# A change to a kernel

A Trainium2 kernel in Tile. Each change is traced through the code before it is run; then its result is given, and at the end why.

## The inputs

From the reference program:

~~~python
D_MODEL = 1024
BATCH = 1
SEQ = 256
DEPTH = 2
LRU_WIDTH = D_MODEL // 2
LRU_HEADS = 8
LRU_HEAD_DIM = LRU_WIDTH // LRU_HEADS
CONV_WIDTH = 4
LRU_C = 8.0
RWKV_WIDTH = D_MODEL // 2
RWKV_HEAD_DIM = 64
RWKV_HEADS = RWKV_WIDTH // RWKV_HEAD_DIM
DECAY_LORA = 64
AAA_LORA = 64
GATE_LORA = 128
RWKV_IN = 3 * RWKV_WIDTH + DECAY_LORA + AAA_LORA + GATE_LORA
EVEN_IN = 2 * LRU_WIDTH + RWKV_IN
GN_EPS = 64e-5
DIFF_HEAD_DIM = 64
DIFF_HEADS = D_MODEL // (2 * DIFF_HEAD_DIM)
DIFF_V_DIM = 2 * DIFF_HEAD_DIM
QKV_DIM = 2 * DIFF_HEADS * 2 * DIFF_HEAD_DIM + DIFF_HEADS * DIFF_V_DIM
ROPE_DIM = DIFF_HEAD_DIM // 4
ROPE_THETA = 500000.0
Q_BLOCK = 128
FFN_DIM = 2816
N_EXPERTS = 8
TOP_K = 2
EXPERT_DIM = 3584
RMS_EPS = 1e-6
kernel_name = 'hybrid_rglru_rwkv7_diffattn_moe'
F32 = jnp.float32
~~~

The reference program's inputs, by name, type and shape:

~~~text
x: float32 [1, 256, 1024]
positions: int32 [1, 256]
e_ln_mix: float32 [1, 1024]
e_w_in: float32 [1, 1024, 2816]
e_conv_w: float32 [1, 4, 512]
e_conv_b: float32 [1, 512]
e_gate_a_w: float32 [1, 8, 64, 64]
e_gate_a_b: float32 [1, 512]
e_gate_x_w: float32 [1, 8, 64, 64]
e_gate_x_b: float32 [1, 512]
e_lru_lambda: float32 [1, 512]
e_shift_mu: float32 [1, 1792]
e_w0: float32 [1, 512]
e_w2: float32 [1, 64, 512]
e_a0: float32 [1, 512]
e_a2: float32 [1, 64, 512]
e_g2: float32 [1, 128, 512]
e_k_k: float32 [1, 512]
e_k_a: float32 [1, 512]
e_r_k: float32 [1, 8, 64]
e_gn_w: float32 [1, 512]
e_gn_b: float32 [1, 512]
e_w_out: float32 [1, 1024, 1024]
e_ln_ffn: float32 [1, 1024]
e_ffn_gate: float32 [1, 1024, 2816]
e_ffn_up: float32 [1, 1024, 2816]
e_ffn_down: float32 [1, 2816, 1024]
o_ln_mix: float32 [1, 1024]
o_w_qkv: float32 [1, 1024, 3072]
o_q_norm: float32 [1, 64]
o_k_norm: float32 [1, 64]
o_lambda_q1: float32 [1, 64]
o_lambda_k1: float32 [1, 64]
o_lambda_q2: float32 [1, 64]
o_lambda_k2: float32 [1, 64]
o_subln: float32 [1, 128]
o_w_o: float32 [1, 1024, 1024]
o_ln_ffn: float32 [1, 1024]
o_router: float32 [1, 1024, 8]
o_moe_gate: float32 [1, 8, 1024, 3584]
o_moe_up: float32 [1, 8, 1024, 3584]
o_moe_down: float32 [1, 8, 3584, 1024]
~~~

## The kernel

This version passes the check below. Parts that the changes do not touch are left out, as marked.

~~~python
import itertools
import math
from contextlib import ExitStack
import numpy as np
import concourse.bass as bass
import concourse.bacc as bacc
import concourse.tile as tile
from concourse import mybir
from concourse.bass_utils import run_bass_kernel_spmd
F32 = mybir.dt.float32
F32R = mybir.dt.float32r
I32 = mybir.dt.int32
U8 = mybir.dt.uint8
AF = mybir.ActivationFunctionType
ALU = mybir.AluOpType
AX = mybir.AxisListType
PSUM = bass.MemoryType.PSUM
D = 1024
T = 256
NE = 8
FFN = 2816
ED = 3584
LAMBDA_INIT = 0.8 - 0.6 * math.exp(-0.3)
RMS_EPS = 1e-6
GN_EPS = 64e-5
C_DECAY = math.exp(-0.5)
NEG = -1.0e30
CAP = 96
CAPS = (96, 96, 96, 96, 96, 64, 64, 64)
BATCHES = ((0,), (5, 1), (2, 6), (3, 4), (7,))
UNITS = (256, 256, 256, 128)
NR3 = 2
PC = {}
# ... lines 34 to 39 left out
NPC = _n
CF = {"ident": (0, 128), "blk2": (128, 2), "iota8": (130, 8), "freq": (138, 8), "su": (146, 128),
      "ones": (274, 128), "blk": (402, 128), "iota": (530, 128), "caus": (658, 256), "id32": (914, 32)}
NCF = 946
NCF0 = 146
LEVELS = (1, 2, 4, 8, 16)
NCI = 256 + 32 * len(LEVELS)
# ... lines 47 to 50 left out
    def put(name, v):
        a, w = CF[name]
        cf[:, a:a + w] = v
# ... lines 54 to 73 left out
PLAN = "hhhhhhhhhhhhhhhhhhhhhhhhaahhhhhhaahaahhaaahhhhahhhbbbahhabhhhhhhbhaa0hb0h0h0hhhhfbhcbbfhfbfb0fhfcfhfchhhhb0ffffhhchbcb1111hcfcc1fgchhfffchf1hhccgcgg1hdgdf0ddddggfddgdfc2222gg2dd22ddd333ggff333f3ggggooooonoooN"
PLAN2 = "qqqqqqqqqQQQkkkQQqkqkqqQQ0QQQ0QQqQ1QQQQ1QK0v22QqqkKqqqqQk13KvKv2vvvVKK3vv4w45K3vV654VwyyxyozoV75V6vwVxV67VV7xVzozo"
K_ORDER = (0, 2, 1, 3, 4, 6, 5, 7)
NWARM = 8
def body(tc, I, out, stop=None):
    nc = tc.nc
    V, S, G, PE = nc.vector, nc.scalar, nc.gpsimd, nc.tensor
    with ExitStack() as ctx:
        def pool(st, name, bufs, **k):
            return st.enter_context(tc.tile_pool(name=name, bufs=bufs, reuse_waits="tile", **k))
# ... lines 84 to 87 left out
        xr = resid.tile([128, 2, D], F32, name="x")
        for t in range(2):
            nc.sync.dma_start(xr[:, t, :], I["x"][:, t, :])
        cf = consts.tile([128, NCF], F32, name="cf")
        pc = consts.tile([128, NPC], F32, name="pc")
        ci = consts.tile([128, NCI], U8, name="ci")
        nc.sync.dma_start(cf[:, :NCF0], I["cf"][:, :NCF0])
        def C(name):
            a, w = CF[name]
            return cf[:, a:a + w]
        def P(name, i=None):
            a, w = PC[name]
            return pc[:, a:a + w] if i is None else pc[:, a + i:a + i + 1]
        ident = C("ident")
        def split(hi, lo, src, E=V):
            S.activation(hi, src, AF.Copy)
            E.tensor_tensor(lo, src, hi.bitcast(F32), op=ALU.subtract)
        wps = [pool(ctx, "wp", 3)] * 3
        nw = [0]
        def load(src, n=2048):
            pl, tag = raws[nraw[0] % len(raws)]
            raw = pl.tile([128, 2048], F32, name="raw", tag=tag)
            nraw[0] += 1
            nc.sync.dma_start(raw[:, :n], src)
            return raw
        def hi_lo():
            pl = wps[nw[0] % len(wps)]
            nw[0] += 1
            w = pl.tile([128, 2, 1024], F32R, name="w")
            return w[:, 0], w[:, 1]
        def wsplit(raw, i):
            hi, lo = hi_lo()
            split(hi, lo, raw[:, i * 1024:(i + 1) * 1024])
            return hi, lo
        def wtile(src, parts, n=2048):
            raw = load(src, n)
            return [wsplit(raw, i) for i in range(parts)]
        class Stream:
            def __init__(self, srcs):
                self.srcs, self.raws, self.used = iter(srcs), [], 0
            def load_to(self, n):
                while len(self.raws) < n:
                    self.raws.append(load(next(self.srcs)))
            def next(self):
                self.used += 1
                self.load_to(self.used)
                return self.raws[self.used - 1]
        def mm(o, l, r, start=True, stop=True):
            PE.matmul(o, l, r, start=start, stop=stop, skip_group_check=True)
        def mm3(o, lh, rh, start, stop):
            mm(o, lh[0], rh[0], start, False)
            mm(o, lh[0], rh[1], False, False)
            mm(o, lh[1], rh[0], False, stop)
        def mm6(prods, start, stop):
            for n, (o, l, r) in enumerate(prods):
                mm(o, l[0], r[0], start and all(o is not q[0] for q in prods[:n]), False)
                mm(o, l[1], r[0], False, False)
            for n, (o, l, r) in enumerate(prods):
                mm(o, l[0], r[1], False, stop and all(o is not q[0] for q in prods[n + 1:]))
        def rsqrt_steps(pl, x, n, name):
            y = pl.tile([128, n], I32, name=name + "y")
            t = pl.tile([128, n], F32, name=name + "t")
# ... lines 150 to 159 left out
        def result_of(g):
            while True:
                try:
                    next(g)
                except StopIteration as r:
                    return r.value
        def rsqrt(*a):
            return result_of(rsqrt_steps(*a))
        def x_part(hT, ps, tag, h, gain, ks=None):
            for k in (range(4 * h, 4 * h + 4, 2) if ks is None else ks):
                p = ps.tile([128, 2, T], F32, name=tag)
# ... lines 171 to 184 left out
        def sq_part(ss, h, junk):
            for t in range(2):
                S.activation(junk, xr[:, t, h * 512:(h + 1) * 512], AF.Square, accum_out=ss[:, h, t:t + 1])
        def rstd_steps(pl, ss, name):
            V.tensor_tensor(ss[:, 0, :], ss[:, 0, :], ss[:, 1, :], op=ALU.add)
            yield
            V.tensor_scalar(ss[:, 0, :], ss[:, 0, :], 1.0 / D, RMS_EPS, op0=ALU.mult, op1=ALU.add)
            yield
            return (yield from rsqrt_steps(pl, ss[:, 0, :], 2, name))
        def rstd(*a):
            return result_of(rstd_steps(*a))
        def add_half(acc, h):
            w = slice(h * 512, (h + 1) * 512)
            for t in range(2):
                V.tensor_tensor(xr[:, t, w], acc[t], xr[:, t, w], op=ALU.add)
        def tok_steps(acc, aT, ks, wt, start, stop):
            for n, k in enumerate(ks):
                hi, lo = wt[n // 2]
                w = slice((n % 2) * 512, (n % 2 + 1) * 512)
                for t in range(2):
                    tt = slice(t * 128, (t + 1) * 128)
                    mm3(acc[t], (aT[0][:, k, tt], aT[1][:, k, tt]), (hi[:, w], lo[:, w]),
                        start and n == 0, stop and n == len(ks) - 1)
                yield
        def tok_mm(*a):
            run(tok_steps(*a))
        def run(g):
            for _ in g:
                pass
        def seq(*gens):
            for g in gens:
                yield from g
        def together(*gens):
            gens = list(gens)
            while gens:
                gens = [g for g in gens if next(g, g) is not g]
        def dump():
            nc.sync.dma_start(out.rearrange("(t p) d -> p t d", p=128), xr)
        hTp = pool(ctx, "hT", 1)
        def new_hT():
            return (hTp.tile([128, 8, T], F32R, name="hThi"), hTp.tile([128, 8, T], F32R, name="hTlo"))
        ssp = pool(ctx, "ssp", 2)
        with ExitStack() as st:
# ... lines 228 to 233 left out
            dp = one.tile([128, 72], F32, name="dp")
            _d = [0]
            def dcol(n):
                a = _d[0]
                _d[0] += n
                return dp[:, a:a + n]
            def affine(name, n, a, b=0.0):
                c = dcol(n)
                V.tensor_scalar(c, P(name), a, b, op0=ALU.mult, op1=ALU.add)
                return c
            start = ExitStack()
            start.enter_context(tc.manual_schedule())
            raw0 = raws[0][0].tile([128, 2048], F32, name="raw")
# ... lines 247 to 251 left out
            with tc.tile_pool(name="m_n", bufs=1) as tp:
                ss = ssp.tile([128, 2, 2], F32, name="ss")
                junk = tp.tile([128, 2, 512], F32, name="junk")
                xn = tp.tile([128, 2, D], F32, name="xn")
                rs = [None, None]
                def norm0(t):
                    S.activation(junk[:, 0], xr[:, t, :512], AF.Square, accum_out=ss[:, 0, t:t + 1])
                    V.scalar_tensor_tensor(junk[:, 1], xr[:, t, 512:], 1.0, xr[:, t, 512:], op0=ALU.mult,
                                           op1=ALU.mult, accum_out=ss[:, 1, t:t + 1])
                    yield
                    s = ss[:, 0, t:t + 1]
                    V.tensor_tensor(s, s, ss[:, 1, t:t + 1], op=ALU.add)
                    yield
                    V.tensor_scalar(s, s, 1.0 / D, RMS_EPS, op0=ALU.mult, op1=ALU.add)
                    yield
                    rs[t] = yield from rsqrt_steps(ssp, s, 1, f"rs{t}")
                p = psw.tile([128, 128], F32, name="pw")
# ... lines 269 to 281 left out
                pk = [(psc if k % 2 else pse).tile([128, 2, T], F32, name="pc" if k % 2 else "pe") for k in range(4)]
# ... lines 283 to 304 left out
            def load_w(i):
                wq[i] = wtile(I["w_in"][i], 2)
            def proj(i):
                if i // 2 not in wq:
                    load_w(i // 2)
                hi, lo = wq[i // 2][i % 2]
                p = psw.tile([128, T], F32, name="pw")
                for k in range(8):
                    w = slice(k * 128, (k + 1) * 128)
                    mm3(p, (hi[:, w], lo[:, w]), (hT[0][:, k, :], hT[1][:, k, :]), k == 0, k == 7)
                    if k in (2, 5):
                        yield
                yield
                return p
            wq[0] = wt0
            wq[1] = wt1
            lora = one.tile([128, 3, 512], F32, name="lora")
            nc.sync.dma_start(lora, I["lora"])
            nc.sync.dma_start(cf[:, NCF0:], I["cf"][:, NCF0:])
            with tc.tile_pool(name="m_ci", bufs=1) as tp:
                ci32 = tp.tile([128, NCI], I32, name="ci32")
# ... lines 326 to 332 left out
            zero = one.tile([128, 128], F32, name="zero")
            V.memset(zero, 0.0)
            def shifted(dst, p, i):
                S.activation(dst, p, AF.Copy, scale=omu[:, i:i + 1])
                V.scalar_tensor_tensor(dst[:, 1:], p[:, :T - 1], P("mu", i), dst[:, 1:],
                                       op0=ALU.mult, op1=ALU.add)
# ... lines 339 to 342 left out
            for i in range(4):
                t_ = ab.tile([128, 2, 2, 2, 2, 128], F32, name=f"AB{i}")
                G.memset(t_, 0.0)
                ABs.append(t_)
                t_ = ab.tile([128, 4, 128], F32, name=f"G{i}")
                G.memset(t_, 0.0)
                Gs.append(t_)
            for i in range(2):
                t_ = ab.tile([128, len(LEVELS), 4, 32], F32, name=f"X{i}")
# ... lines 352 to 354 left out
                t_ = ab.tile([64, 4, 64], F32, name=f"R64{i}")
# ... lines 356 to 371 left out
            wa = one.tile([128, T], F32, name="wa")
            xg = one.tile([128, T], F32, name="xg")
            def low_rank():
                p = [psw.tile([128, T], F32, name="pw") for _ in range(2)]
# ... lines 376 to 391 left out
            gw = one.tile([128, 2, 4, 128], F32, name="gw")
            yT = (one.tile([128, 8, T], F32R, name="yThi"), one.tile([128, 8, T], F32R, name="yTlo"))
            osb = one.tile([128, 2, 8, 64], F32, name="osb")
            mask = ci[:, 0:256][:, None, :].to_broadcast([128, 2, 256])
            st_ = [{} for _ in range(4)]
            def elem(hp):
                d = st_[hp]
                cs = slice(hp * 128, (hp + 1) * 128)
                k0 = wk.tile([128, T], F32, name="k0")
                shifted(k0, (yield from proj(2 + 3 * hp)), 6 + hp)
                r0 = wk.tile([128, T], F32, name="r0")
                shifted(r0, (yield from proj(3 + 3 * hp)), 2 + hp)
                v0 = wk.tile([128, T], F32, name="v0")
                shifted(v0, (yield from proj(4 + 3 * hp)), 10 + hp)
                pd = pse.tile([128, 2, T], F32, name="pe")
                mm(pd[:, 0, :], lora[:, 0, cs], wa)
                mm(pd[:, 1, :], lora[:, 1, cs], wa)
                ta = wk.tile([128, T], F32, name="ta", bufs=1)
                w = wk.tile([128, T], F32, name="tmp")
# ... lines 411 to 414 left out
                Wc = wk.tile([128, 2, 129], F32, name="Wc", bufs=1)
                Wi = wk.tile([128, 2, 128], F32, name="Wi", bufs=1)
                mid = wk.tile([128, 3], F32, name="mid", bufs=4)
# ... lines 418 to 426 left out
                sq = wk.tile([128, T], F32, name="tmp")
                S.activation(sq, k0, AF.Square, scale=P("k_k", hp))
                pn = pse.tile([128, 2, T], F32, name="pe")
# ... lines 430 to 432 left out
                kss = wk.tile([128, 4], F32, name="kss")
                V.tensor_scalar(kss, pn[:, 0, 0:4], 1e-24, None, op0=ALU.max)
                rn = rsqrt(wk, kss, 4, "kn")
                rnb = wk.tile([128, 4, 64], F32, name="rnb", bufs=1)
                S.activation(rnb, rn[:, :, None].to_broadcast([128, 4, 64]), AF.Copy)
                pn = pse.tile([128, 2, T], F32, name="pe")
# ... lines 439 to 441 left out
                kk = wk.tile([128, 2, 128], F32, name="kk", bufs=1)
# ... lines 443 to 445 left out
                ar = wk.tile([128, 2, 2, 128], F32, name="ar", bufs=4)
                V.scalar_tensor_tensor(ar[:, 0], kk, -1.0, Wc[:, :, 0:128], op0=ALU.mult, op1=ALU.mult)
                V.tensor_tensor(ar[:, 1], r0.rearrange("p (a b) -> p a b", a=2), Wc[:, :, 1:], op=ALU.mult)
                bw = wk.tile([128, 2, 128], F32, name="bw")
# ... lines 450 to 452 left out
                tk = wk.tile([128, T], F32, name="tmp")
                S.activation(tk, ta, AF.Identity, scale=kah[:, hp:hp + 1], bias=okah[:, hp:hp + 1])
                V.tensor_tensor(k0, k0, tk, op=ALU.mult)
                kw = wk.tile([128, 2, 128], F32, name="kw")
                V.tensor_tensor(kw, k0.rearrange("p (a b) -> p a b", a=2), Wi, op=ALU.mult)
                yield
                qb = wk.tile([128, T], F32, name="tmp")
                V.scalar_tensor_tensor(qb, r0, P("r_k", hp), k0, op0=ALU.mult, op1=ALU.mult)
                pb = pse.tile([128, 2, T], F32, name="pe")
                mm(pb[:, 0, :], C("blk"), qb)
                b_ = one.tile([128, T], F32, name=f"bon{hp}")
# ... lines 464 to 466 left out
            def ptile(hp):
                return psi[hp % 2].tile([128, 4, 128], F32, name="pi")
            def ctile():
                return psc.tile([128, 4, 128], F32, name="pc")
            def scores(hp):
                d = st_[hp]
                bw, kw, ar, v0 = d["bw"], d["kw"], d["ar"], d["v0"]
                AB = ABs[hp]
# ... lines 475 to 487 left out
                tok = ab.tile([128, 4, 128], F32, name="tok", bufs=4)
# ... lines 489 to 491 left out
            def inverse(hp):
# ... lines 493 to 495 left out
                def blk(i, n=32):
                    return slice(i * n, (i + 1) * n)
                def AT(c, rows, cols):
                    return ABs[hp][rows, 0, c // 2, c % 2, 0, cols]
                def blocks_mm(lhs, rhs):
                    p = ptile(hp)
                    for c in range(4):
                        for i in range(4):
                            mm(p[blk(i), c, 0:32], lhs(c, blk(i)), rhs(c, blk(i)))
                    return p[:, :, 0:32]
                R = None
                for n in range(nl):
                    Xp = blocks_mm(lambda c, b: AT(c, b, b), lambda c, b: id32[b] if n == 0 else R[b, c, :])
                    om = ci[:, 256 + 32 * n:288 + 32 * n][:, None, :].to_broadcast([128, 4, 32])
                    X = Xs[q][:, n]
# ... lines 511 to 514 left out
                    else:
                        Rp = blocks_mm(lambda c, b: Gm[b, c, :], lambda c, b: X[b, c, :])
                        R = wk.tile([128, 4, 32], F32, name=f"R{q}", bufs=1)
                        S.activation(R, Rp, AF.Copy)
                    Gm = wk.tile([128, 4, 32], F32, name=f"Gm{q}", bufs=1)
# ... lines 520 to 529 left out
                X = wk.tile([128, 4, 32], F32, name=f"R{q}", bufs=1)
# ... lines 531 to 546 left out
                X = wk.tile([128, 4, 64], F32, name=f"X64{q}", bufs=1)
# ... lines 548 to 554 left out
            def chain(hp):
                d = st_[hp]
                AB = ABs[hp]
                tok, ar, mid, Gf = d["tok"], d["ar"], d["mid"], Gs[hp]
                Sb = None
                for t in range(2):
# ... lines 561 to 567 left out
                    xs = wk.tile([128, 128], F32, name="xs", bufs=4)
# ... lines 569 to 574 left out
                    sa = wk.tile([128, 128], F32, name="sa", bufs=4)
# ... lines 576 to 578 left out
                    if t == 0:
                        mm(px[:, 2, :], tok[:, 3, :], vt, True, False)
                        mm(px[:, 2, :], tok[:, 2, :], sa, False, True)
                        Sb = wk.tile([128, 128], F32, name="Sb")
# ... lines 583 to 597 left out
            def gnorm(hp):
                o4 = osb[:, :, 2 * hp:2 * hp + 4, :]
                st8 = wk.tile([128, 2, 2, 4], F32, name="gst")
# ... lines 601 to 603 left out
                o2 = wk.tile([128, 2, 4, 64], F32, name="o2", bufs=1)
# ... lines 605 to 611 left out
                pg = pse.tile([128, 2, T], F32, name="pe")
# ... lines 613 to 616 left out
                pu = pse.tile([128, 2, T], F32, name="pe")
                for q in range(2):
                    mm(pu[:, q, :], lora[:, 2, (hp + q) * 128:(hp + q + 1) * 128], xg)
                for q in range(2):
                    hq = hp + q
                    y_ = wk.tile([128, T], F32, name="tmp")
# ... lines 623 to 626 left out
            hv_ = one.tile([128, 4, T], F32, name="hv")
            def lru(j):
                xc = wk.tile([128, T], F32, name="xc", bufs=1)
                tav = wk.tile([128, T], F32, name="tav", bufs=1)
                txv = wk.tile([128, T], F32, name="txv", bufs=1)
                av = wk.tile([128, T], F32, name="av", bufs=1)
# ... lines 633 to 638 left out
                pgt = psw.tile([128, 2, T], F32, name="pw")
# ... lines 640 to 645 left out
                a2 = wk.tile([128, T], F32, name="tmp2")
# ... lines 647 to 654 left out
            def lru_gate(*js):
              for j in js:
                p = yield from proj(18 + j)
                g2 = wk.tile([128, T], F32, name="tmp2")
                S.activation(g2, p, AF.Square)
                V.tensor_scalar(g2, g2, 0.044715, 1.0, op0=ALU.mult, op1=ALU.add)
                V.tensor_tensor(g2, g2, p, op=ALU.mult)
                S.activation(g2, g2, AF.Tanh, scale=math.sqrt(2.0 / math.pi))
                V.scalar_tensor_tensor(g2, g2, 1.0, p, op0=ALU.add, op1=ALU.mult)
                V.scalar_tensor_tensor(g2, g2, 0.5, hv_[:, j, :], op0=ALU.mult, op1=ALU.mult)
                split(yT[0][:, j, :], yT[1][:, j, :], g2)
                yield
            hT1 = new_hT()
            ss1 = ssp.tile([128, 2, 2], F32, name="ss")
            def out_half(kh):
                for h in range(2):
                    acc = [psw.tile([128, 512], F32, name="pw") for _ in range(2)]
                    yield from tok_steps(acc, yT, range(4 * kh, 4 * kh + 4), wtile(I["w_out"][2 * h + kh], 2), True, True)
                    add_half(acc, h)
                    if kh == 1:
                        x_part(hT1, pse, "pe", h, "ln1")
                        sq_part(ss1, h, wk.tile([128, 512], F32, name="o2", bufs=1))
            ch = [chain(hp) for hp in range(4)]
            def heads():
                yield from low_rank()
                wt1.append(wsplit(raw1, 1))
                for hp in range(4):
                    yield from elem(hp)
                    yield from scores(hp)
                    if hp == 0:
                        nc.sync.dma_start(gw, I["gates"])
            def tail(g, name):
                yield from g
            def norm_of(hp):
                gnorm(hp)
                yield
            over = set()
            todo = {"h": (heads(), ())}
            for hp in range(4):
                todo["abcd"[hp]] = tail(inverse(hp), f"i{hp}"), (f"h{hp}",) + ((f"i{hp - 2}",) if hp > 1 else ())
                todo["0123"[hp]] = tail(chain(hp), f"c{hp}"), (f"i{hp}",)
            todo["n"] = norm_of(0), ("c0", "c1")
            todo["f"] = seq(lru(0), lru(1), lru(2), lru(3)), ("h0",)
            todo["g"] = lru_gate(0, 1, 2, 3), ("l0",)
            todo["o"] = out_half(0), ("g3",)
            used = []
            def step(n):
                g, need = todo[n]
                if n == "g" and min(used.count("g") // 4, 3) > used.count("f") // 6 - 1:
                    return False
                if not over.issuperset(need):
                    return False
                if next(g, todo) is todo:
                    del todo[n]
                    return True
                used.append(n)
# ... lines 711 to 723 left out
            for n in PLAN:
                late_.append(n)
                k = 0
                while k < len(late_):
                    m = late_[k]
                    if m not in todo:
                        late_.pop(k)
                    elif m not in late_[:k] and step(m):
                        late_.pop(k)
                        k = 0
                    else:
                        k += 1
            while any(n not in "fgo" for n in todo):
                for n in list(todo):
                    if n in todo:
                        step(n)
            early.close()
# ... lines 741 to 745 left out
            for n in "fgo":
                while n in todo:
                    step(n)
            run(out_half(1))
# ... lines 750 to 754 left out
        def expert_weights():
            def rows(m, r, u):
                per = 8 if m == "m_gu" else 4
                e = ranks[r]
                for i in range(per * u, per * u + (per if UNITS[u] == 256 else per // 2)):
                    yield I[m][e, i] if isinstance(e, int) else I[m][bass.ds(e, 1), i].rearrange("e p n -> (e p) n")
            last = None
            for r in itertools.chain(*BATCHES):
# ... lines 763 to 772 left out
        def tables():
            rows = tabp.tile([128, 5, 64], F32, name="rows")
            nc.scalar.dma_start(rows, I["rows"].broadcast_to([128, 5, 64]))
            posi = tabp.tile([128, 2], I32, name="posi")
            nc.scalar.dma_start(posi, I["pos"])
            posf = tabp.tile([128, 2], F32, name="posf")
            V.tensor_copy(posf, posi)
            ang = tabp.tile([128, 2, 8], F32, name="ang")
            for t in range(2):
                V.tensor_scalar(ang[:, t, :], C("freq"), posf[:, t:t + 1], None, op0=ALU.mult)
            rk = tabp.tile([128, 2, 8], F32, name="rk")
            MAGIC = 12582912.0
# ... lines 785 to 792 left out
            sn = tabp.tile([128, 2, 8], F32, name="sn")
            cn = tabp.tile([128, 2, 8], F32, name="cn")
# ... lines 795 to 798 left out
            tab = tabp.tile([128, 2, 4, 2, 8], F32, name="tab")
# ... lines 800 to 804 left out
            dots = tabp.tile([128, 2], F32, name="dots")
            for n in range(2):
                jk = tabp.tile([128, 64], F32, name="jk")
# ... lines 808 to 810 left out
            nlam = tabp.tile([128, 1], F32, name="nlam")
            V.tensor_tensor(nlam, dots[:, 1:2], dots[:, 0:1], op=ALU.subtract)
            V.tensor_scalar(nlam, nlam, LAMBDA_INIT, None, op0=ALU.subtract)
            subg = tabp.tile([128, 1], F32, name="subg")
            V.tensor_scalar(subg, P("sub"), 1.0 - LAMBDA_INIT, None, op0=ALU.mult)
            rt = tabp.tile([128, 8, NE], F32, name="rt")
# ... lines 817 to 821 left out
        comb = rout.tile([128, 2, NE], F32, name="comb")
        slot = rout.tile([128, 3, NE], F32, name="slot")
        comb2 = rout.tile([128, 2, NE], F32, name="comb2")
        slot2 = rout.tile([128, 3, NE], F32, name="slot2")
        key = rout.tile([128, NE], F32, name="key")
        key8 = rout.tile([128, NE], F32, name="key8")
        rank = rout.tile([128, NE], mybir.dt.uint32, name="rank")
        perm = rout.tile([128, NE, NE], F32, name="perm")
        pjk = rout.tile([128, 3, NE, NE], F32, name="pjk")
        cmax = rout.tile([128, 2], F32, name="cmax")
        cint = rout.tile([128, 1], I32, name="cint")
        m8 = rout.tile([128, 2, 8], F32, name="m8")
        i8 = rout.tile([128, 2, 8], mybir.dt.uint32, name="i8")
        f8 = rout.tile([128, 2, 8], F32, name="f8")
        o12 = rout.tile([128, 2, 2, NE], F32, name="o12")
        sel = rout.tile([128, 2, NE], F32R, name="sel")
        cr = rout.tile([128, 2, 128], F32R, name="cr")
        ge = rout.tile([128, 2, 2], F32, name="ge")
        with ExitStack() as st:
# ... lines 841 to 846 left out
            pr = pst.tile([128, 2, T], F32, name="pt")
            for t in range(2):
                mm(pr[:, 0, t * 128:(t + 1) * 128], rs[:, t:t + 1].to_broadcast([128, 128]), ident)
            rb = one.tile([128, T], F32, name="rb")
            S.activation(rb, pr[:, 0, :], AF.Copy)
            rb2 = rb[:, None, :].to_broadcast([128, 2, T])
            fT = (one.tile([128, 22, T], F32R, name="fThi"), one.tile([128, 22, T], F32R, name="fTlo"))
            def up(src):
                wt = wtile(src, 2)
                p = ps.tile([128, 2, T], F32, name="pu")
                for a in range(2):
                    hi, lo = wt[a]
                    for k in range(8):
                        w = slice(k * 128, (k + 1) * 128)
                        mm3(p[:, a, :], (hi[:, w], lo[:, w]), (hT[0][:, k, :], hT[1][:, k, :]), k == 0, k == 7)
                return p
            def down(acc, h, c):
                if c < 5:
                    wt = wtile(I["f_down"][h, c], 2)
                else:
                    wt = wtile(I["f_dtail"][h], 1, 1024)
                tok_mm(acc, fT, range(4 * c, min(4 * c + 4, 22)), wt, c == 0, c == 5)
            acc = [psa.tile([128, 512], F32, name=f"acc{t}") for t in range(2)]
            for j in range(11):
                pg = up(I["f_gate"][j])
                pu = up(I["f_up"][j])
                g = wk.tile([128, 2, T], F32, name="g")
                u = wk.tile([128, 2, T], F32, name="u")
# ... lines 875 to 884 left out
            ss2 = ssp.tile([128, 2, 2], F32, name="ss")
            for h in range(2):
                if h == 1:
                    acc = [psa.tile([128, 512], F32, name=f"acc{t}") for t in range(2)]
                for c in range(0 if h else 5, 6):
                    down(acc, h, c)
                add_half(acc, h)
                x_part(hT, pst, "pt", h, "ln2")
                sq_part(ss2, h, wk.tile([128, 2, T], F32, name="u").rearrange("p a b -> p (a b)"))
        if stop == "ffn":
            return dump()
        with ExitStack() as st:
# ... lines 897 to 905 left out
            rs2 = ssp.tile([128, 2], F32, name="rs2")
            V.tensor_tensor(rs2, rs, rs, op=ALU.mult)
            V.tensor_scalar(rs2, rs2, 1.0 / 64, None, op0=ALU.mult)
            def qkv(j):
                pq = [psq.tile([128, 512], F32, name="pq") for _ in range(2)]
                for h in range(2):
                    yield from tok_steps(pq, hT, range(4 * h, 4 * h + 4), wtile(I["w_qkv"][2 * j + h], 2), h == 0, h == 1)
                return pq
            oT = (one.tile([128, 8, T], F32R, name="oThi"), one.tile([128, 8, T], F32R, name="oTlo"))
            qT = [one.tile([128, 8, T], F32, name="qT0")]
            qT.append(two.tile([128, 8, T], F32, name="qT1"))
            def late(n):
                return lp.tile([128, 512], F32, name=n)
            vs = two.tile([128, 2, D], F32, name="vs")
            caus = C("caus")
            def qk_in(hh, d):
                d["ss"] = ss = wk.tile([128, 2, 2, 8], F32, name="qss")
                d["qs"] = qs = raw5.tile([128, 2048], F32, name="raw").rearrange(
                    "p (q t g d) -> p q t g d", q=2, t=2, g=8)
                for q in range(2):
                    pq = yield from qkv(2 * q + hh)
                    for t in range(2):
                        sq = late("qsq").rearrange("p (g d) -> p g d", d=64)
                        S.activation(qs[:, q, t], pq[t].rearrange("p (g d) -> p g d", d=64), AF.Copy)
                        S.activation(sq, qs[:, q, t], AF.Square)
                        V.tensor_reduce(ss[:, q, t, :], sq, axis=AX.X, op=ALU.add)
                        yield
            def qk_fin(hh, d):
# ... lines 934 to 941 left out
                for t in range(2):
# ... lines 943 to 945 left out
                    m = wk.tile([128, 4, 2, 8, 8], F32, name="rm", bufs=1)
# ... lines 947 to 952 left out
                    for q in range(2):
                        p = pss.tile([128, 4, 128], F32, name="pt")
# ... lines 955 to 957 left out
                        S.activation(qT[q][:, 4 * hh:4 * hh + 4, t * 128:(t + 1) * 128], p, AF.Copy,
                                     scale=P("qg" if q == 0 else "kg"))
                        yield
            def v_in(hh):
                pq = yield from qkv(4 + hh)
                for t in range(2):
                    S.activation(vs[:, t, hh * 512:(hh + 1) * 512], pq[t], AF.Copy, scale=rs[:, t:t + 1])
                    yield
            cols = (slice(0, 128), slice(128, 384))
            aTs = [None] * 8
            def soft(h):
                mx = wk.tile([128, 4], F32, name="mx")
                sm = wk.tile([128, 4], F32, name="sm")
                s = wk.tile([128, 2, 384], F32, name="s")
                ps_ = [pss.tile([128, 384], F32, name="pt") for _ in range(2)]
# ... lines 973 to 997 left out
                pt = ps.tile([128, 4, 128], F32, name="pa")
                for b in range(3):
                    PE.transpose(pt[:, b, :], s[:, 0, b * 128:(b + 1) * 128], ident)
                aTs[h] = aT = wk.tile([128, 3, 128], F32, name="aT", bufs=6)
                S.activation(aT, pt[:, 0:3, :], AF.Copy)
                yield
            def weigh(h0):
                po = pso.tile([128, 2, 2, 128], F32, name="po")
# ... lines 1006 to 1015 left out
                ss = wk.tile([128, 2, 2], F32, name="oss")
# ... lines 1017 to 1022 left out
                p = ps.tile([128, 2, 2, 128], F32, name="pa")
# ... lines 1024 to 1033 left out
            def w_o(h, wt, kh, t, b0=0):
                tt = slice(t * 128, (t + 1) * 128)
                for b, (hi, lo) in enumerate(wt, b0):
                    k = 4 * kh + 2 * b
                    mm6([(acc[h][t], (oT[0][:, k + i, tt], oT[1][:, k + i, tt]),
                          (hi[:, i * 512:(i + 1) * 512], lo[:, i * 512:(i + 1) * 512])) for i in range(2)],
                        k == 0, k == 6)
            def added(h, t):
                w = slice(h * 512, (h + 1) * 512)
                V.tensor_tensor(xr[:, t, w], acc[h][t], xr[:, t, w], op=ALU.add)
            def turned(h, t):
                p = pss.tile([128, 4, 128], F32, name="pt")
                for k in range(4):
                    PE.transpose(p[:, k, :], xr[:, t, h * 512 + k * 128:h * 512 + (k + 1) * 128], ident)
                S.activation(rT[:, 4 * h:4 * h + 4, t * 128:(t + 1) * 128], p, AF.Copy)
            def logits(h, t):
                for k in range(4 * h, 4 * h + 4):
                    mm(pl[t][:, :NE], rT[:, k, t * 128:(t + 1) * 128], rt[:, k, :], k == 0, k == 7)
# ... lines 1052 to 1073 left out
            def squared(h, t):
                w = slice(h * 512, (h + 1) * 512)
                S.activation(late("qsq"), xr[:, t, w], AF.Square, accum_out=ss3[:, h, t:t + 1])
            def warm(n):
                p = ps.tile([128, 512], F32, name="pa")
                for _ in range(n):
                    mm(p, cr[:, 0, :], oT[0][:, 0:2, :])
            def stagger(gens):
                live = []
                for g in list(gens) + [None, None]:
                    if g is not None:
                        live.append(g)
                    live = [x for x in live if next(x, x) is not x]
                for g in live:
                    for _ in g:
                        pass
            d0, d1 = {}, {}
            def first_out():
                for h in range(2):
                    acc[h] = [psq.tile([128, 512], F32, name="pq") for _ in range(2)]
                    wt = wtile(I["w_o"][2 * h], 2)
                    for t in range(2):
                        w_o(h, wt, 0, t)
                        yield
# ... lines 1098 to 1100 left out
            for h in range(8):
                todo2[str(h)] = [soft(h), ["K" if h > 3 else "k"] + ([str(h - 2)] if h > 1 else [])
                                 + (["wxyz"[h // 2 - 3]] if h > 5 else [])]
            for n in range(4):
                todo2["wxyz"[n]] = [weigh(2 * n), [str(2 * n), str(2 * n + 1), "vV"[n // 2]] + (["wxyz"[n - 2]] if n > 1 else [])]
            length = dict(q=20, k=7, Q=20, K=7, v=10, V=10, o=4)
            length.update({c: 3 for c in "01234567wxyz"})
            count2 = {c: 0 for c in length}
            used2 = []
            def step2(c):
                if any(count2[x] < length[x] for x in todo2[c][1]):
                    return False
                next(todo2[c][0])
                count2[c] += 1
                used2.append(c)
                return True
            late_ = []
            for c in PLAN2:
                late_.append(c)
                k = 0
                while k < len(late_):
# ... lines 1122 to 1124 left out
                    elif m not in late_[:k] and step2(m):
                        late_.pop(k)
                        k = 0
                    else:
                        k += 1
            while any(count2[c] < length[c] for c in length):
# ... lines 1131 to 1136 left out
            rT = one.tile([128, 8, T], F32, name="rT", tag="qT0")
            ss3 = ssp.tile([128, 2, 2], F32, name="ss")
            pp = pso.tile([128, 3, NE], F32, name="po")
# ... lines 1140 to 1145 left out
            W = Stream(expert_weights())
# ... lines 1147 to 1151 left out
            pl[0] = psq.tile([128, 512], F32, name="pq")
# ... lines 1153 to 1161 left out
            pl[1] = psq.tile([128, 512], F32, name="pq")
# ... lines 1163 to 1182 left out
                next(norm)
            rs3 = result_of(norm)
            run(second)
            warm(2)
        if stop == "attn":
            ms.close()
            return dump()
        mid_st.close()
        with ExitStack() as st:
            wk = pool(st, "e_wk", 2)
            raws = raws + [(wps[0], "w")] * 3 + [(wps[3], "w")] + [(pool(st, "raw3", NR3), "raw")] * NR3
            psg = pool(st, "e_psg", 1, space=PSUM)
            psd = pool(st, "e_psd", 1, space=PSUM)
            ps = pool(st, "e_ps", 3, space=PSUM)
            xa = wk.tile([128, 2, D], F32, name="xa", bufs=1)
            ln3 = P("ln3")
            def ranking():
                V.scalar_tensor_tensor(key, slot[:, 2, :], 8.0, C("iota8"), op0=ALU.mult, op1=ALU.subtract)
                V.memset(key[:, 0:1], 1.0e6)
                V.max(key8, key)
                V.max_index(rank, key8, key)
                V.tensor_copy(key8, rank)
                V.tensor_tensor(perm, key8[:, :, None].to_broadcast([128, NE, NE]),
                                C("iota8")[:, None, :].to_broadcast([128, NE, NE]), op=ALU.is_equal)
                ordered(slot2, slot, 3)
            def read_ranks():
                for r in range(1, NE):
                    ranks[r] = nc.values_load(rank[0:1, r:r + 1].bitcast(I32), engines=[mybir.EngineType.SP],
                                              min_val=0, max_val=NE - 1)
            def ordered(dst, src, n):
                V.tensor_tensor(pjk[:, :n], src[:, :, None, :].to_broadcast([128, n, NE, NE]),
                                perm[:, None, :, :].to_broadcast([128, n, NE, NE]), op=ALU.mult)
                V.tensor_reduce(dst, pjk[:, :n], axis=AX.X, op=ALU.add)
            def onehot(batch, caps, base):
                n = sum(caps)
                oh = wk.tile([128, 2, 2 * CAP], F32, name="oh", bufs=1)
                ohs = wk.tile([128, 2, 2 * CAP], F32, name="ohs", bufs=1)
                for t in range(2):
                    o = 0
                    for r, cap in zip(batch, caps):
                        sl = (slot2 if ranked else slot)[:, t, r:r + 1]
                        iot = C("iota")[:, :cap]
                        if base is not None:
                            V.tensor_scalar(oh[:, t, o:o + cap], iot, float(base + CAPS[r]), sl, op0=ALU.add,
                                            op1=ALU.is_equal)
                        else:
                            V.tensor_scalar(oh[:, t, o:o + cap], iot, sl, None, op0=ALU.is_equal)
                        o += cap
                    V.tensor_scalar(ohs[:, t, :n], oh[:, t, :n], rs3[:, t:t + 1], None, op0=ALU.mult)
                return oh, ohs
            def gather(xg, ohs, k, n):
                p = ps.tile([128, 2, 2 * CAP], F32, name="pt")
                for i in range(2):
                    for t in range(2):
                        mm(p[:, i, :n], xr[:, t, (k + i) * 128:(k + i + 1) * 128], ohs[:, t, :n], t == 0, t == 1)
                S.activation(xg[:, k, :n], p[:, 0, :n], AF.Copy, scale=ln3[:, k:k + 1])
                V.tensor_scalar(xg[:, k + 1, :n], p[:, 1, :n], ln3[:, k + 1:k + 2], None, op0=ALU.mult)
            def back(oT, oh, caps):
                p = ps.tile([128, 2, 2, 128], F32, name="pt")
                o = 0
                for a, cap in enumerate(caps):
                    for t in range(2):
                        PE.transpose(p[:cap, a, t, :], oh[:, t, o:o + cap], ident)
                    S.activation(oT[:cap, a], p[:cap, a], AF.Copy)
                    o += cap
            def hidden(W, G, n, xs):
                p = psg.tile([128, 3, 512], F32, name="gu")
                per = 256 // n
                for k in range(8):
                    if k % per == 0:
                        w = W.next()
# ... lines 1254 to 1257 left out
                sg = wk.tile([128, 3, 256], F32, name="sg", bufs=1)
# ... lines 1259 to 1261 left out
            def turn(sg, G, n):
                nq = n // 128
                hT = wk.tile([128, 6, 128], F32, name="hT")
                todo_ = [(g, q) for g in range(G) for q in range(nq)]
                for b in range(0, len(todo_), 4):
                    part = todo_[b:b + 4]
                    p = ps.tile([128, 4, 128], F32, name="pt")
                    for i, (g, q) in enumerate(part):
                        PE.transpose(p[:, i, :], sg[:, g, q * 128:(q + 1) * 128], ident)
                    S.activation(hT[:, b:b + len(part), :], p[:, :len(part), :], AF.Copy)
                return hT[:, :G * nq].rearrange("p (g q) (c s) -> p g q c s", q=nq, c=4)
            DOWN = {3: [(0, 0, 0, 512, 0, 0, 1), (1, 1, 0, 512, 0, 0, 1), (2, 2, 0, 512, 0, 0, 1),
# ... lines 1274 to 1277 left out
            def down(W, dn, hT, G, n, first, last):
                nq = n // 128
                for i in range(4 * nq):
                    c, q = divmod(i, nq)
                    if i % 2 == 0:
                        w = W.next()
                    o = i % 2 * 1024
                    for cg, g, a, wd, b, at, fresh in DOWN[G]:
                        mm(dn[32 * cg:32 * cg + 32, b, at:at + wd], hT[:, g, q, c, :], w[:, o + a:o + a + wd],
                           first and i == 0 and bool(fresh), last and i == 4 * nq - 1)
            def give_back(r, a, dn, G, oT, fresh, done):
                n = 32 * G
                y = wk.tile([128, D], F32, name="y", bufs=1)
                yh = wk.tile([128, D], F32R, name="yh", bufs=1)
                yl = wk.tile([128, D], F32R, name="yl", bufs=1)
                S.activation(y[:n, :512], dn[:n, 0, :], AF.Copy)
                if G == 2:
                    V.tensor_copy(y[:n, 512:], dn[64:128, 0, :])
                else:
                    V.tensor_copy(y[:n, 512:768], dn[:n, 1, :256])
                    for g in range(3):
                        src = dn[96:128, g // 2, g % 2 * 256:(g % 2 + 1) * 256]
                        dst = y[32 * g:32 * g + 32, 768:]
                        if g % 2:
                            V.tensor_copy(dst, src)
                        else:
                            S.activation(dst, src, AF.Copy)
                for h in range(2):
                    w = slice(h * 512, (h + 1) * 512)
                    split(yh[:n, w], yl[:n, w], y[:n, w])
                def give(h, t):
                    w = slice(h * 512, (h + 1) * 512)
                    p = ps.tile([128, 512], F32, name="pt")
                    for v in (yh, yl):
                        mm(p, oT[:n, a, t, :], v[:n, w], v is yh, v is yl)
                    V.scalar_tensor_tensor(xa[:, t, w], p, comb2[:, t, r:r + 1], (xr if fresh else xa)[:, t, w],
                                           op0=ALU.mult, op1=ALU.add)
                    if done:
                        nc.sync.dma_start(out[t * 128:(t + 1) * 128, w], xa[:, t, w])
                return [lambda h=h, t=t: give(h, t) for h in range(2) for t in range(2)]
            def experts(base, W, first=None, second=None):
                def caps_of(batch):
                    return [CAPS[r] if base is None else CAP for r in batch]
                def new_batch(b):
                    caps = caps_of(BATCHES[b])
                    oh, ohs = onehot(BATCHES[b], caps, base)
                    xg = wk.tile([128, 8, 2 * CAP], F32, name="xg")
                    oT = wk.tile([128, 2, 2, 128], F32R, name="ohT", bufs=3)
                    return xg, oT, [lambda k=k: gather(xg, ohs, k, sum(caps)) for k in range(0, 8, 2)] + \
                        [lambda: back(oT, oh, caps)]
                xg, oT, todo = new_batch(0)
                for f in todo:
                    f()
                todo = []
                if first:
                    first()
                last = None
                for b, batch in enumerate(BATCHES):
                    for a, r in enumerate(batch):
                        caps = caps_of(batch)
                        G, at = caps[a] // 32, sum(caps[:a])
                        more = []
                        if a == len(batch) - 1 and b < len(BATCHES) - 1:
                            nxg, noT, more = new_batch(b + 1)
                        def xs(k, g):
                            return xg[:, k, at + 32 * g:at + 32 * g + 32]
                        for u, n in enumerate(UNITS):
                            sg = hidden(W, G, n, xs)
                            if last:
                                lr, la, lG, lu, lhT, ldn, loT = last
                                down(W, ldn, lhT, lG, UNITS[lu], lu == 0, lu == len(UNITS) - 1)
                                if lu == len(UNITS) - 1:
                                    todo += give_back(lr, la, ldn, lG, loT, lr == 0 and base is None, False)
                            if u == 0:
                                dn = psd.tile([128, 2, 512], F32, name="dn")
                            last = r, a, G, u, turn(sg, G, n), dn, oT
                            if second:
                                second()
                                second = None
                            if u in (0, 3):
                                for f in more[:2 if u == 0 else None]:
                                    f()
                                more = more[2:]
                            else:
                                for f in todo[:2]:
                                    f()
                                todo = todo[2:]
                    if b < len(BATCHES) - 1:
                        xg, oT = nxg, noT
                lr, la, lG, lu, lhT, ldn, loT = last
                down(W, ldn, lhT, lG, UNITS[lu], lu == 0, True)
                for f in give_back(lr, la, ldn, lG, loT, False, True):
                    f()
            def token_weights():
                V.tensor_tensor(ge[:, :, 1], m8[:, :, 1], m8[:, :, 0], op=ALU.subtract)
                V.tensor_tensor(ge[:, :, 1], ge[:, :, 1], rs3, op=ALU.mult)
                S.activation(ge[:, :, 1], ge[:, :, 1], AF.Tanh, scale=0.5)
                V.tensor_scalar(ge[:, :, 0], ge[:, :, 1], -0.5, 0.5, op0=ALU.mult, op1=ALU.add)
                V.tensor_scalar(ge[:, :, 1], ge[:, :, 1], 0.5, 0.5, op0=ALU.mult, op1=ALU.add)
                V.tensor_tensor(o12, o12, ge[:, :, :, None].to_broadcast([128, 2, 2, NE]), op=ALU.mult)
                V.tensor_tensor(comb, o12[:, :, 0], o12[:, :, 1], op=ALU.add)
                ordered(comb2, comb, 2)
                for i, (r0, r1) in enumerate(((0, 5), (5, NE))):
                    V.tensor_reduce(cmax[:, i:i + 1], slot2[:, 2, r0:r1], axis=AX.X, op=ALU.max)
                V.tensor_scalar(cmax[:, 1:2], cmax[:, 1:2], float(CAPS[0] - CAPS[7]), None, op0=ALU.add)
                V.tensor_tensor(cmax[:, 0:1], cmax[:, 0:1], cmax[:, 1:2], op=ALU.max)
                V.tensor_copy(cint, cmax[:, 0:1])
            ranked = False
            def first():
                nonlocal ranked
                ranking()
                ranked = True
                W.load_to(len(raws))
                token_weights()
            experts(None, W, first, read_ranks)
            ms.close()
            cnt = nc.values_load(cint[0:1, 0:1], min_val=0, max_val=T + CAP)
            for over in (0, CAP):
                with tc.If(cnt > CAP + over):
                    experts(over, Stream(expert_weights()))
def _pack(inputs):
    f = {k: np.asarray(v) for k, v in inputs.items()}
    cf, ci = _shape_constants()
    A = {"cf": cf, "ci": ci}
    def cols(v):
        return v.reshape(-1, 128).T
    def blocks(w, nk, width):
        R, Cc = w.shape[-2:]
        lead = w.shape[:-2]
        n = len(lead)
        w = w.reshape(lead + (R // (128 * nk), nk, 128, Cc // width, width))
        w = w.transpose(tuple(range(n)) + (n + 3, n, n + 2, n + 1, n + 4))
        return np.ascontiguousarray(w).reshape(lead + (Cc // width * (R // (128 * nk)), 128, nk * width))
    def pairs(w):
        Cc = w.shape[1]
        w = w.reshape(8, 128, Cc // 256, 2, 128).transpose(2, 1, 3, 0, 4)
        return np.ascontiguousarray(w).reshape(Cc // 256, 128, 2048)
# ... lines 1415 to 1417 left out
    tiles = [w[:, 2560:2688], w[:, 2688:2816]]
# ... lines 1419 to 1432 left out
    for a, n in ((0, 256), (1024, 256), (2048, 256), (3072, 128)):
        w = np.stack([f[k][0][..., a:a + 4 * n].reshape(NE, 8, 128, 4, n) for k in ("o_moe_gate", "o_moe_up")], axis=4)
        gu.append(w.reshape(NE, 8, 128, 8 * n) if n == 256 else
                  w.reshape(NE, 4, 2, 128, 1024).transpose(0, 1, 3, 2, 4).reshape(NE, 4, 128, 2048))
    A["m_gu"] = np.ascontiguousarray(np.concatenate(gu, axis=1))
# ... lines 1438 to 1440 left out
    def put(name, v):
        a, n = PC[name]
        pcv[:, a:a + n] = v.reshape(128, n)
# ... lines 1444 to 1476 left out
def kernel(**inputs):
    A = _pack(inputs)
    nc = bacc.Bacc("TRN2", target_bir_lowering=False, num_devices=1)
    I = {k: nc.dram_tensor(k, v.shape, mybir.dt.from_np(v.dtype), kind="ExternalInput").ap() for k, v in A.items()}
    o = nc.dram_tensor("out_0_dram", (T, D), F32, kind="ExternalOutput").ap()
    with tile.TileContext(nc) as tc:
        body(tc, I, o)
    r = run_bass_kernel_spmd(nc, [A], core_ids=[0])
    return r.results[0]["out_0_dram"].reshape(1, T, D)
~~~

## The check

Each version is built for the chip and then run in the instruction-level simulator with its race detector on. The run must end, and the outputs must be finite and agree with the reference within bounds. A version can fail by a data race, a semaphore race, a deadlock, NaN or inf, wrong values, a read of memory that it has not written, or a refusal by the build. The simulator fills memory that was never written with NaN and refuses most reads of bytes that still belong to an earlier tile. Tile gives a tile its slot at its first write; tiles of one tag take their slots in the order in which the code first writes them, while other ready work may be reordered; a deadlock over slots is found when the kernel is built.

## Change 1, to the kernel above

~~~diff
--- before.py
+++ after.py
@@ -1326,9 +1326,9 @@
                     return xg, oT, [lambda k=k: gather(xg, ohs, k, sum(caps)) for k in range(0, 8, 2)] + \
                         [lambda: back(oT, oh, caps)]
                 xg, oT, todo = new_batch(0)
-                for f in todo:
+                for f in todo[:4]:
                     f()
-                todo = []
+                later, todo = todo[4:], []
                 if first:
                     first()
                 last = None
@@ -1339,6 +1339,7 @@
                         more = []
                         if a == len(batch) - 1 and b < len(BATCHES) - 1:
                             nxg, noT, more = new_batch(b + 1)
+                            more, later = more[:2] + later + more[2:], []
                         def xs(k, g):
                             return xg[:, k, at + 32 * g:at + 32 * g + 32]
                         for u, n in enumerate(UNITS):
@@ -1355,9 +1356,9 @@
                                 second()
                                 second = None
                             if u in (0, 3):
-                                for f in more[:2 if u == 0 else None]:
+                                for f in more[:3 if u == 0 else None]:
                                     f()
-                                more = more[2:]
+                                more = more[3:]
                             else:
                                 for f in todo[:2]:
                                     f()
~~~

### Trace

1. The hunks, all in `experts`.
- Hunk 1: only `todo[:4]`, the four `gather` calls of batch 0, run before `first()`. The fifth entry, `back(oT, oh, caps)` of batch 0, is kept in `later`. It reads tag `oh` (bufs=1), takes a PSUM `pt` tile (bufs=3) and writes tag `ohT` (bufs=3).
- Hunk 2: `later` is placed at index 2 of `more`, after two gathers of the next batch.
- Hunk 3: three entries of `more` run at u == 0 instead of two, and `more = more[3:]`.

2. List counts. `new_batch` returns `range(0, 8, 2)` gathers plus one `back`, five entries.
- b=0, batch (0,), a=0 is last: `more` = [g0, g2, back0, g4, g6, back1]. u=0 runs g0, g2, back0. u=3 runs g4, g6, back1.
- b=1, a=0 (r=5): `more = []`, nothing runs. At a=1 (r=1) `later` is empty and `more` = [g0, g2, g4, g6, back2]. u=0 runs three gathers, u=3 runs g6 and back2.
- b=2 and b=3 repeat that pattern, and b=4 builds no batch.
Every entry runs exactly once. `later` is rebound at the top of each `experts` call, so the two `tc.If` passes follow the same path.

3. What does back0 read? The closure holds batch 0's tile from `oh = wk.tile([128, 2, 2 * CAP], F32, name="oh", bufs=1)`, call it oh0. It reads `PE.transpose(p[:cap, a, t, :], oh[:, t, o:o + cap], ident)` with cap=96, o=0, t=0 and 1. Columns 0:96 were written by `V.tensor_scalar(oh[:, t, o:o + cap], iot, sl, None, op0=ALU.is_equal)` in `new_batch(0)`. The closure names the right tile and the region is written.

4. When is the next `oh` written? At b=0, `new_batch(1)` calls `onehot` at once, not through a lambda. It allocates oh1 under the same tag and writes columns 0:64 (r=5) and 64:160 (r=1). In the passing code back0 was traced before this point. Now oh1's first write is traced while oh0 has a reader still to come. With one slot, the oh1 write has to wait for the release of oh0, which depends on all its accessors, back0's two transposes included.

5. Can back0 run ahead of that write? Its inputs oh0 and `ident` are ready. It also needs two new slots.
- `ohT`: oT0 is first written in back0, oT1 in back1 at u=3. The order holds and three slots exist, so this one closes.
- `pt`: back0 does `p = ps.tile([128, 2, 2, 128], F32, name="pt")`, and its first write must follow every earlier first write of tag `pt` in code order.

6. The `pt` tiles in code order at b=0. Four come from batch 0's gathers. At u=0, `turn(sg, 3, 256)` has nq=2 and six (g, q) pairs, so two tiles. Then g0 of batch 1, g2 of batch 1, and only then back0. The body of `hidden` is partly left out, and the order of these last three does not depend on it. So back0's first transpose comes after the first write of g0's tile.

7. What does g0's first write need? It is `mm(p[:, i, :n], xr[:, t, ...], ohs[:, t, :n], t == 0, t == 1)` with n=160, reading ohs1. ohs1 is written by `V.tensor_scalar(ohs[:, t, :n], oh[:, t, :n], rs3[:, t:t + 1], None, op0=ALU.mult)`, which reads oh1.

8. The chain, link by link:
- the oh1 write waits for oh0's release;
- the release waits for back0's transposes;
- those wait, by tag order, for g0's matmul into `pt`;
- that matmul waits for ohs1;
- ohs1 waits for oh1.
The chain returns to its start. Three `pt` slots do not open it, because the binding constraint is first-write order within the tag rather than the slot count. No printed line copies oh0 or gives `oh` a second slot.

9. Remaining places. `ohs` (bufs=1): all four readers of ohs0 still precede `new_batch(1)`, which frees that slot in time. oT0 is first read by `give`, built at b=1, u=0 and run at u=1, after back0. The extra gather at u=0 in later batches writes the second `xg` slot, whose previous readers belong to a finished batch. For b≥1, `back` runs at u=3 of the previous batch, ahead of the next `onehot`. No operand, shape or pool size is new.

10. Weighing. The slot cycle of step 8 holds on every schedule and arises in the first `experts(None, W, first, read_ranks)` call. A deadlock over slots is found when the kernel is built, so it comes before any stale read of `oh` or wrong value could appear in the simulator. The forecast is a deadlock reported at build.

Verdict before the run: it deadlocks (chance of passing: 6 in 100).

### Result

The version deadlocked.

~~~text
DeadlockException: Deadlock detected!
Tile oh_5960 (needed by I-5962, InstTensorScalarPtr from kernel.py::1229) is waiting for a slot of tag 'oh' (without tag= or offset=, a tile's tag is its name) of pool 'e_wk' (bufs=1); all of that tag's slots are held by oh_5890.
Tile raw_6430 (needed by I-6431, InstDMACopy from kernel.py::111) is waiting for a slot of tag 'raw' (without tag= or offset=, a tile's tag is its name) of pool 'raw2' (bufs=5); all of that tag's slots are held by raw_5715, raw_6328, raw_6360, raw_6374, raw_6388.
If the tiles on a line above must be live at the same time, raise bufs= for their tag or give some of them another tag.
  line 1483, in kernel: with tile.TileContext(nc) as tc:
~~~

## Trying a fix

Step 8 already found this fault. In the message, oh_5960 is batch 1's tile and oh_5890 batch 0's, held in the single slot of 'oh' in 'e_wk' for the deferred `back`. The raw_6430 line is likely downstream stalling. A repair must trace `back` before the next `onehot`; a second slot would cost SBUF of unknown headroom.

~~~diff
--- before.py
+++ after.py
@@ -1338,7 +1338,4 @@
                         G, at = caps[a] // 32, sum(caps[:a])
                         more = []
-                        if a == len(batch) - 1 and b < len(BATCHES) - 1:
-                            nxg, noT, more = new_batch(b + 1)
-                            more, later = more[:2] + later + more[2:], []
                         def xs(k, g):
                             return xg[:, k, at + 32 * g:at + 32 * g + 32]
@@ -1356,4 +1353,9 @@
                                 second()
                                 second = None
+                            if u == 0 and a == len(batch) - 1 and b < len(BATCHES) - 1:
+                                for f in later:
+                                    f()
+                                later = []
+                                nxg, noT, more = new_batch(b + 1)
                             if u in (0, 3):
                                 for f in more[:3 if u == 0 else None]:
~~~

The deferred `back` stays after `first()` and the first `hidden` and `turn`, but its transposes and its `pt` tile now precede the `oh` write and gathers of batch 1, so the cycle is gone. Each later `back` still runs at u == 3. No slot or byte is added. The new risk is that every `onehot` moves behind the u == 0 `turn`; its inputs are ready and its tiles' readers are traced earlier, so a second fault looks unlikely. Chance of passing: 92 in 100.

The patched version passed the check.

The run bears out that the new order removes the cycle; the patched version was not run on a chip. It cures the fault and keeps `back` behind `first()`, but gives up its place after two gathers and moves later `onehot` calls. "A repair must trace" is too strong: a second `oh` slot also breaks the cycle on paper. "every `onehot`" is false: batch 0's stays put. No other place needs mending.

## Why change 1 failed

The rule that decides the case is Tile's: a slot is freed only after all accessors of its tile, including one traced after the tile that wants the slot. The single slot comes from `bufs=1` in `onehot`. Of the cycle, the message prints only this wait; the `pt` link is inferred from the code. Before the change, `for f in todo:` ran batch 0's `back` before the next `onehot`.

On a chip. The build stops while the instructions are being ordered, so no program exists and nothing reaches a chip.

The trace in hindsight. Step 4 found the wait for the `oh` slot and step 8 closed the cycle; both hold. Step 6 touched left-out lines of `hidden`, said so, and did not depend on them. The trace did not foresee the 'raw' line. It named no second fault, and none showed in the patched version, although its order differs from the one that step 9 read.

To carry over. When a deferred call is moved past the next allocation of a tag it reads, count the tiles of that tag live at once against `bufs`. Then check whether anything that the deferred call waits for, such as an operand, a slot or its own new tile's place within its tag, depends on work that needs the waiting tile.
